# A change to a kernel

A Trainium2 kernel in raw Bass. Each change is traced through the code before it is run; then its result is given, and at the end why.

## The inputs

From the reference program:

~~~python
D_MODEL = 1024
BATCH = 1
SEQ = 512
DEPTH = 2
HEAD_DIM = 64
FOX_HEADS = 8
RET_HEADS = 8
FOX_WIDTH = FOX_HEADS * HEAD_DIM
RET_WIDTH = RET_HEADS * HEAD_DIM
EVEN_MIX_WIDTH = FOX_WIDTH + RET_WIDTH
FOX_Q_BLOCK = 128
RET_CHUNK = 128
EVEN_SIZES = (FOX_WIDTH, FOX_WIDTH, FOX_WIDTH, FOX_HEADS, RET_WIDTH, RET_WIDTH, RET_WIDTH, EVEN_MIX_WIDTH)
EVEN_IN = sum(EVEN_SIZES)
EVEN_SPLITS = tuple(int(v) for v in np.cumsum(EVEN_SIZES)[:-1])
NSA_HEADS = 16
NSA_KV_GROUPS = 4
NSA_HEADS_PER_GROUP = NSA_HEADS // NSA_KV_GROUPS
NSA_WIDTH = NSA_HEADS * HEAD_DIM
NSA_KV_WIDTH = NSA_KV_GROUPS * HEAD_DIM
N_BRANCH = 3
CMP_BLOCK = 32
CMP_STRIDE = 16
CMP_HIDDEN = 256
SLC_BLOCK = 64
SLC_TOPK = 16
WINDOW = 512
NSA_Q_BLOCK = 64
ODD_SIZES = (NSA_WIDTH,) + (NSA_KV_WIDTH,) * 6 + (NSA_HEADS * N_BRANCH, NSA_WIDTH)
ODD_IN = sum(ODD_SIZES)
ODD_SPLITS = tuple(int(v) for v in np.cumsum(ODD_SIZES)[:-1])
RMS_EPS = 1e-6
GN_EPS = 1e-5
NEG = -1e30
FORCE_BONUS = 1e6
def setup_inputs(seed=0):
    out = dict(first_inputs(seed))
    for name, value in second_inputs(seed + 1).items():
        if name != "x":
            out[name + "_2"] = value
    return out
def setup_inputs(seed=0):
    import zlib
    import numpy as np
    out = dict(_drawn_inputs(seed))
    spreads = {}
    factors = {'even_b_f': 3.383,
     'odd_b_gate': 4.829,
     'odd_pe_k': 8.0,
     'odd_pe_v': 2.674,
     'norm_mix_2': 3.634,
     'norm_mem_2': 23.878,
     'norm_ffn_2': 12.174,
     'hg_out_gain_2': 21.301,
     'sa_q_gain_2': 134.562,
     'sa_k_gain_2': 113.313,
     'mem_q_gain_2': 8.0,
     'mem_k_gain_2': 25.074}
    for name, (base, spread) in spreads.items():
        noise = np.random.default_rng([zlib.crc32(name.encode()), seed]).standard_normal(out[name].shape)
        drawn = base * np.exp(spread * noise) if base else spread * noise
        out[name] = __import__('jax').numpy.asarray(drawn.astype(out[name].dtype))
    for name, factor in factors.items():
        out[name] = (out[name] * factor).astype(out[name].dtype)
    return out
~~~

## The kernel

This version passes the check below. Parts that the changes do not touch are left out, as marked.

~~~python
from contextlib import ExitStack
import numpy as np
import concourse.bass as bass
from concourse import mybir
f32 = mybir.dt.float32
f32r = mybir.dt.float32r
bf16 = mybir.dt.bfloat16
u32 = mybir.dt.uint32
ALU = mybir.AluOpType
ACT = mybir.ActivationFunctionType
AX = mybir.AxisListType
P = 128
# ... lines 13 to 42 left out
FOX_UNITS, ODD_UNITS, MEM_UNITS, SA_UNITS = 16, 64, 8, 8
SEC_FIRST = FOX_UNITS + ODD_UNITS
SNAKE = ((0, 0), (0, 1), (1, 1), (1, 0)), ((0, 1), (0, 0), (1, 0), (1, 1))
# ... lines 46 to 61 left out
def step_width(s):
    return 2 * P if SEC_FIRST <= s < SEC_FIRST + MEM_UNITS else P * step_tile(s) + P
def rows_of(h):
    return slice(HD * h, HD * h + HD)
def program(nc, w, c, out):
    ctx = ExitStack()
    with ctx:
# ... lines 69 to 71 left out
        def sem(name):
            if name not in made:
                made[name] = ctx.enter_context(nc.semaphore(name))
            return made[name]
# ... lines 76 to 114 left out
        PSUM = sb(ctx, "pair_sums", [P, 4, 8])
        RSUM = sb(ctx, "one_over_sum", [P, 8])
# ... lines 117 to 235 left out
        A_P = sb(ov, "pair_probs", [P, 2, 2, T])
# ... lines 237 to 263 left out
        PS = ctx.enter_context(nc.psum_tensor("psum", [P, 8, 512], f32))
# ... lines 265 to 284 left out
        def probs_t(s, h):
            if s // 2 % 2 == 0:
                half = A_PT[:, h].rearrange("p a (b q) -> p (a b) q", b=2)
            elif s < SEC_FIRST:
# ... lines 289 to 293 left out
        def pair_t(p):
            return O_OT[p % 2][:, :] if p < SEC_FIRST // 4 else S_OT[:, p % 2, :]
        def half_free(eng, s):
            n = (s - FOX_UNITS) // 2
            if n >= 2:
                eng.wait_ge(sem("half_values"), n - 1)
            elif n >= 0:
                eng.wait_ge(sem("pair_values"), FOX_UNITS)
        def odd_source(i, n):
            first = SNAKE[i % 2][0][1]
            b = (0, 2 + first, 3 - first, 1)[n]
# ... lines 305 to 307 left out
        def _(sp):
# ... lines 309 to 360 left out
            for i in range(4):
                for gp in (0, 2) if i % 2 == 0 else (0, 1):
                    q = SNAKE[i % 2][gp][1]
                    if i:
                        before = 3 - [one for _, one in SNAKE[(i - 1) % 2]][::-1].index(q)
                        sp.wait_ge(sem("pair_max"), 2 * (FOX_UNITS + 16 * (i - 1) + 4 * before + 4))
# ... lines 367 to 399 left out
        def _(pool):
# ... lines 401 to 441 left out
            with nc.allow_non_contiguous_dma(reason="gain vectors, once"):
                for i, (name, first) in list(enumerate(GAINS))[1:]:
                    load(GAIN[:, i, first:NK], w[name][0].rearrange("(k p) -> p k", p=P), "const")
# ... lines 445 to 530 left out
            for p in range(16):
                i, gp = divmod(p, 4)
# ... lines 533 to 550 left out
            pool.wait_ge(rstd_ready, RSTD["sec"])
            nc.gpsimd.tensor_tensor(RN[:, NORMS["sec"], :], RN[:, NORMS["sec"], :], RN[:, NORMS["fin"], :],
                                    ALU.mult).then_inc(rstd_ready, 1)
            small_split(2)
            split_ahead("sa_i")
            pool.wait_ge(sem("small_done"), 3)
            load(MASKF[:, :], c["causal_f32"], "sa_tables")
            def index_adds(g):
                for n in range(3 * g, 3 * g + 3):
                    t, h = n // 8, n % 8
                    k = P * (t + 2)
                    pool.wait_ge(sem("index_relu"), n + 1)
                    if h:
                        before = RL[:, 0, 0:k] if h == 1 else SCO[:, t, 0:k]
                        nc.gpsimd.tensor_tensor(SCO[:, t, 0:k], before, RL[:, n % 2, 0:k], ALU.add).then_inc(
                            sem("index_added"), 2 if h == 1 else 1)
                        nc.gpsimd.drain()
            for g in range(2 * R):
                index_adds(g)
                split(CH["hg_f"] + R * (g // R + 1), 1, range(g % R, g % R + 1))
            load(G_R[:, :], c["scan_reset"], "scan_reset")
            nc.gpsimd.memset(G_A[:, :, :, :], 0.0).then_inc(sem("hg_zero"), 1)
            split(CH["sa_n"] + R, 1)
            pool.wait_ge(sem("hg_cumsum"), 1)
            load(G_M[:, :, :], c["tree_masks"], "sec_tables")
            split(CH["sa_n"] + 2 * R, 1)
            split(CH["hg_n"] + R, 1, range(2))
            pool.wait_ge(sem("mean_sa"), 1)
            power(RS[:, 0:56], SS[:, 0:56]).then_inc(sem("rstd_sa"), 1)
            split(CH["hg_n"] + R, 1, range(2, R))
            split(CH["hg_n"] + 2 * R, 1)
            pool.wait_ge(sem("mean_hgo"), 1)
            power(RS[:, 0:16], SS[:, 0:16]).then_inc(sem("rstd_hgo"), 1)
            split_around_norm("sec_out", "ffn")
            split_ahead("ffn_in")
            split(CH["ffn_out"] + R, 4)
            for r in range(2):
                pool.wait_ge(high_ready, CH["ffn_out"] + 5 * R + r + 1)
                nc.gpsimd.tensor_tensor(WL[:, r], RAW[:, r], WH[:, r].bitcast(f32),
                                        ALU.subtract).then_inc(split_ready, 1)
        @block.scalar
        def _(act):
            def split(n0, blocks, slots=range(R)):
                def body(i):
                    for r in slots:
                        act.wait_ge(raw_ready[r], 32 * (n0 // R + i + 1))
                        act.wait_ge(chunk_done, n0 + R * i + r + 1)
                        nc.scalar.activation(WH[:, r], RAW[:, r], ACT.Copy).then_inc(high_ready, 1)
                if blocks == 1:
                    body(0)
                else:
                    with act.Fori(0, blocks) as i:
                        body(i)
            def split_ahead(name):
                split(CH[name] + R, BLOCKS[name])
            def small_split(k):
                act.wait_ge(sem("small_loaded"), 16 * (k + 1))
                nc.scalar.activation(SMH[:, :, :], SMR[:, :, :], ACT.Copy).then_inc(sem("small_high"), 1)
            def split_around_norm(name, use, gain):
                first, after = ("sec", "fin") if use == "fin" else (use, use)
                split(CH[name] + R, 1)
                split(CH[name] + 2 * R, 1, range(1))
                features(first, gain, range(4))
                split(CH[name] + 2 * R, 1, range(1, R))
                for t in range(NT):
                    act.wait_ge(bank_free, 4 + OUT[name] + 4 + t + 1)
                    square(use, t, X[:, t, :], E_V[:, t, :])
                features(first, gain, range(4, NK))
                if use == "fin":
                    for t in range(NT):
                        act.wait_ge(sem("final_scaled"), t + 1)
                        square("sec", t, E_Z[:, t, :], E_Z[:, t, :])
            def square(use, t, src, dst):
                nc.scalar.activation(dst, src, ACT.Square, accum_out=RM[:, NORMS[use], t:t + 1]).then_inc(
                    squares_ready, 1)
            def features(use, gain, ks=range(NK)):
                for k in ks:
                    act.wait_ge(turned, AT[use] + k + 1)
                    g = 0 if gain == G_HG and k < 4 else k
                    scale = 1.0 if gain is None else GAIN[:, gain, g:g + 1]
# ... lines 631 to 639 stand in the diff
                        half_free(act, k)
                        nc.scalar.activation(probs_t(k, 1)[1], PS[:, 5, 0:n].rearrange("p (t q) -> p t q", q=P),
                                             ACT.Copy).then_inc(sem("pair_pt_b"), 1)
                    else:
                        if k >= 2:
                            act.wait_ge(sem("pair_values"), k - 1)
# ... lines 646 to 651 stand in the diff
                    act.wait_ge(sem("pair_max"), 2 * s + h + 1)
                    if s >= 2:
                        act.wait_ge(sem("pair_turned"), 2 * (s - 2) + h + 1)
                    nc.scalar.activation(A_P[:, s % 2, h, 0:n], PS[:, 2 * (s % 2) + h, 0:n], ACT.Exp,
                                         bias=PMAX[:, s % 4, h:h + 1],
# ... lines 657 to 662 stand in the diff
                nc.scalar.activation(WH[:, r], RAW[:, r], ACT.Copy).then_inc(high_ready, 1)
            def split_and_take(name, i, dst, between=None, func=ACT.Copy, norm=None):
                def take(j):
                    scale = 1.0 if norm is None else RN[:, NORMS[norm], j:j + 1]
                    nc.scalar.activation(dst[:, j, :], PS[:, j, :], func, scale=scale).then_inc(bank_free, 1)
                for r in range(R):
                    if between:
                        between(R * i + r)
                    if r == R - 1:
                        for j in range(3):
                            wait_out(act, name, i, j, False)
                            take(j)
                    high(CH[name] // R + 1, i, r)
                wait_out(act, name, i, 3, True)
                take(3)
            def sa_squares(c):
                heads = [(S_N, t, HD * h) for t in range(NT) for h in range(8)]
                heads += [(S_N, t, 768 + HD * h) for t in range(NT) for h in range(4)]
                heads += [(MEMKV, t, HD * h) for t in range(2) for h in range(4)]
                nc.scalar.drain()
                for n in range(14 * c, 14 * c + 14):
                    src, t, a = heads[n]
                    dummy = G_S[:, n % 14 // 4, n % 4 // 2, HD * (n % 2):HD * (n % 2) + HD]
                    last = nc.scalar.activation(dummy, src[:, t, a:a + HD], ACT.Square,
                                                accum_out=SS[:, n:n + 1])
                last.then_inc(sem("sa_squared"), 1)
            def sa_feature(k):
                act.wait_ge(sem("sa_turned"), k + 1)
                which, pair = divmod(k, 2)
                dst = (S_QK[:, pair, :], S_QK[:, 2 + pair, :], M_Q[:, pair, :], M_K[:, pair, :])[which]
                nc.scalar.activation(dst, PS[:, 4 + k % 4, 0:2 * P if which == 3 else T], ACT.Identity,
                                     scale=GAIN[:, 8 + which, 0:1]).then_inc(sem("sa_features"), 1)
            def relus(c):
                for n in range(3 * c, 3 * c + 3):
                    act.wait_ge(sem("index_ready"), n + 1)
                    if n >= 2:
                        act.wait_ge(sem("index_added"), n - 1)
                    k = P * (n // 8 + 2)
                    nc.scalar.activation(RL[:, n % 2, 0:k], PS[:, 4 + n % 4, 0:k], ACT.Relu).then_inc(
                        sem("index_free"), 1)
                    nc.scalar.drain()
                    nc.scalar.activation(RL[:, n % 2, 0:k], RL[:, n % 2, 0:k], ACT.Copy,
                                         scale=I_W[:, n // 8 + 1, n % 8:n % 8 + 1]).then_inc(sem("index_relu"), 1)
            act.dma_start(GROW[:, :], w["even_norm_g"][0].rearrange("(k p) -> k p", p=P)).then_inc(sem("first_gain"), 16)
            split(0, 1, range(1))
            act.wait_ge(sem("first_gain_taken"), 1)
            features("even", G_EVEN, range(4))
            split(0, 1, range(1, 2))
            features("even", G_EVEN, range(4, 6))
            split(0, 1, range(2, 3))
            features("even", G_EVEN, range(6, 8))
            for t in range(NT):
                square("even", t, X[:, t, :], E_V[:, t, :])
            split(0, 1, range(3, 4))
            act.wait_ge(sem("mem_loaded"), 16)
            for t in range(2):
                square("mem", t, H[:, t, :], H[:, 2 + t, :])
            small_split(0)
            split_ahead("even_qk")
            act.wait_ge(sem("const"), 16 * N_CONST)
            features("mem", G_MEM)
            act.wait_ge(sem("forget_abs"), 1)
            nc.scalar.activation(FO[:, :], FO[:, :], ACT.Exp, scale=-1.0)
            nc.scalar.drain()
            nc.scalar.activation(FO[:, :], FO[:, :], ACT.Ln, bias=1.0).then_inc(sem("forget_ln"), 1)
            split_ahead("even_v")
            split_ahead("mem")
            for i in range(2):
                split_and_take("even_z", i, E_Z[:, :, 512 * i:512 * i + 512], func=ACT.Silu, norm="even")
            def fox_high(p):
                if p >= 2:
                    act.wait_ge(sem("pair_scores"), 2 * (4 * (p - 2) + 4))
                nc.scalar.activation(F_K[0][:, p % 2, :], E_UT[:, 4 + p, :], ACT.Copy)
                nc.scalar.activation(F_Q[0][:, p % 2, :], E_UT[:, p, :], ACT.Copy).then_inc(sem("fox_high"), 1)
            for p in range(4):
                if p < 2:
                    fox_high(p)
                act.wait_ge(sem("ret_used"), 4 * p + 4)
                nc.scalar.activation(H[:, :, 512 + P * p:512 + P * p + P].rearrange("p t (h d) -> p h t d", d=HD),
                                     PS[:, 6 + p % 2, :].rearrange("p (h t d) -> p h t d", h=2, t=4),
                                     ACT.Copy).then_inc(sem("ret_taken"), 1)
            for s in range(FOX_UNITS + 2):
                pair_exp(s, 0, FOX_UNITS)
                p, t = divmod(s, 4)
                if t == 3 and p < 2:
                    fox_high(2 + p)
                if t == 3 and p < NT:
                    act.wait_ge(sem("gn_centered"), p + 1)
                    nc.scalar.activation(E_UT[:, 8 + p, :], H[:, p, 512:D], ACT.Square).then_inc(
                        sem("gn_squared"), 1)
            features("even_y", G_GN)
            split_around_norm("even_out", "odd", G_ODD)
            small_split(1)
            split(CH["odd_kv"] + R, 2)
            def cmp_high(i):
                if i:
                    act.wait_ge(chunk_done, R + CH["cmp_k"] + R)
                for ab in range(2):
                    act.wait_ge(sem("cmp_in"), 2 * i + ab + 1)
                    nc.scalar.activation(KS[0][:, ab, :], KIN[ab][:, :], ACT.Copy).then_inc(sem("cmp_high"), 1)
            def cmp_silu(i):
                act.wait_ge(chunk_done, R + CH[("cmp_k", "cmp_v")[i]] + R)
                nc.scalar.activation(HT[:, i, :], PS[:, 4 + i, 0:256], ACT.Silu).then_inc(sem("cmp_silu"), 1)
            def cmp_hidden(i):
                act.wait_ge(sem("cmp_hidden_zero"), 1)
                act.wait_ge(sem("cmp_hidden_turned"), i + 1)
                for h in range(2):
                    nc.scalar.activation(CHID[:, i, h, :, 0:CMP],
                                         PS[:, 6 + i, P * h:P * h + P].rearrange("p (g c) -> p g c", g=4)[:, :, 0:CMP],
                                         ACT.Copy).then_inc(sem("cmp_hidden"), 1)
            def cmp_exp(t):
                act.wait_ge(sem("cmp_shifted"), t + 1)
                nc.scalar.activation(SC[:, t % 2], SC[:, t % 2], ACT.Exp).then_inc(sem("cmp_exp"), 1)
            cmp_high(0)
            split(CH["odd_qa"], 1)
            act.wait_ge(sem("gate_sum"), 1)
            nc.scalar.activation(GATE[:, :, :], GATE[:, :, :], ACT.Sigmoid).then_inc(sem("gates"), 1)
            split(CH["cmp_k"], 2)
            cmp_silu(0)
            cmp_high(1)
            split(CH["cmp_v"], 1, range(1))
            cmp_hidden(0)
            split(CH["cmp_v"], 1, range(1, R))
            split(CH["odd_z"], 1)
            cmp_silu(1)
            def odd_high(i, n, scored):
                b, src = odd_source(i, n)
                act.wait_ge(sem("pair_scores"), 2 * scored)
                nc.scalar.activation(O_S[0][:, b, :], src, ACT.Copy).then_inc(sem("odd_high"), 1)
            def beside_z(n):
                if n == 1:
                    cmp_hidden(1)
                if n in (2, 4, 5, 6):
                    cmp_exp((2, 4, 5, 6).index(n))
                if n == 7:
                    act.wait_ge(chunk_done, R + CH["odd_z"] + R + 2)
                    for one in range(4):
                        odd_high(0, one, FOX_UNITS)
# ... lines 801 to 807 stand in the diff
                    for n in ((), (0,), (1,), (2, 3))[gp]:
                        odd_high(i + 1, n, FOX_UNITS + s + 1)
            features("odd_y", None)
            split_around_norm("odd_out", "fin", G_SEC)
            small_split(2)
            split_ahead("sa_i")
            act.wait_ge(sem("index_w_taken"), 1)
            for n in range(2 * R):
                relus(n)
                high(CH["hg_f"] // R + 1, n // R, n % R)
            NL = len(HALVES)
            def hg_exp(e):
                act.wait_ge(sem("hg_diff"), min(e, NL) + 1)
                buf = G_E[:, e % 2] if e <= NL else G_B[:, :, :]
                nc.scalar.activation(buf, buf, ACT.Exp).then_inc(sem("hg_exp"), 1)
            def beside_sa(n):
                if n == 1:
                    act.wait_ge(sem("hg_abs"), 1)
                    nc.scalar.activation(G_B[:, :, :], G_B[:, :, :], ACT.Exp, scale=-1.0)
                    nc.scalar.drain()
                    nc.scalar.activation(G_B[:, :, :], G_B[:, :, :], ACT.Ln, bias=1.0).then_inc(sem("hg_ln"), 1)
                if n == 2:
                    act.wait_ge(sem("hg_logf"), 1)
                    nc.scalar.activation(G_F[:, 4:8, :], G_F[:, 4:8, :], ACT.Sigmoid, scale=-1.0)
                    nc.scalar.activation(G_F[:, 0:4, :], G_F[:, 0:4, :], ACT.Silu).then_inc(sem("hg_qk"), 1)
                if n >= 4 and n < 7:
                    hg_exp(n - 4)
                if n == 4:
                    nc.scalar.activation(G_X[:, :, :], G_B[:, :, P - 1::P], ACT.Exp).then_inc(sem("hg_lasts"), 1)
                    nc.scalar.drain()
                if n in (5, 7):
                    sa_squares((n - 5) // 2)
            def beside_hg(n):
                if n in (0, 1):
                    sa_squares(2 + n)
                if n in (0, 1, 3, 4, 6, 7):
                    hg_exp(3 + (0, 1, 3, 4, 6, 7).index(n))
                if n in (5, 6):
                    for k in range(4 * n - 20, 4 * n - 16):
                        sa_feature(k)
            for i in range(2):
# ... lines 849 to 855 stand in the diff
                        act.wait_ge(sem("hg_taken"), h + 1)
                        nc.scalar.activation(G_F[:, h, :], PS[:, 4 + h, :], ACT.Square).then_inc(sem("hg_squared"), 1)
            features("sec_y", G_HG)
            split_around_norm("sec_out", "ffn", G_FFN)
            with act.Fori(0, BLOCKS["ffn_in"]) as i:
                def high(r, i=i):
                    act.wait_ge(raw_ready[r], 32 * ((CH["ffn_in"] + R) // R + i + 1))
                    act.wait_ge(chunk_done, CH["ffn_in"] + R + R * i + r + 1)
                    nc.scalar.activation(WH[:, r], RAW[:, r], ACT.Copy).then_inc(high_ready, 1)
                for r in range(R - 1):
                    high(r)
                for j in range(2):
                    act.wait_ge(sem("ffn_gate"), 2 + 2 * i + j + 1)
                    nc.scalar.activation(FT[:, j, :], FT[:, j, :], ACT.Silu).then_inc(sem("ffn_silu"), 1)
                for j in range(2):
                    if j:
                        high(R - 1)
                    act.wait_ge(sem("ffn_mul"), 2 * i + j + 1)
                    nc.scalar.activation(FH[:, bass.ds(2 * i + j, 1), :].rearrange("p a t -> p (a t)"),
                                         FT[:, j, :], ACT.Copy).then_inc(sem("hidden_high"), 1)
            split(CH["ffn_out"] + R, 4)
            for r in range(2):
                n = CH["ffn_out"] + 5 * R + r
                act.wait_ge(raw_ready[r], 32 * (n // R + 1))
                act.wait_ge(chunk_done, n + 1)
                nc.scalar.activation(WH[:, r], RAW[:, r], ACT.Copy).then_inc(high_ready, 1)
        @block.vector
        def _(dve):
            v = nc.vector
            dve.sem_inc(bank_free, 4)
            dve.sem_inc(sem("ffn_gate"), 2)
            dve.sem_inc(sem("ffn_up"), 2)
            def mean(use, nt=NT):
                u = NORMS[use]
                dve.wait_ge(squares_ready, SQUARED[use])
                v.tensor_scalar(RM[:, u, 0:nt], RM[:, u, 0:nt], 1.0 / D, RMS_EPS, ALU.mult, ALU.add).then_inc(
                    mean_ready, 1)
            def spread(n, use):
                dve.wait_ge(sem("spread"), n)
                v.tensor_copy(RB[use][:, :], PS[:, 5, :]).then_inc(sem("spread_taken"), 1)
                v.drain()
            def scaled(dst, bank, use, t=None):
                if t is None:
                    return v.tensor_tensor(dst, bank, RB[use][:, :], ALU.mult)
                return v.tensor_scalar(dst, bank, RN[:, NORMS[use], t:t + 1], None, ALU.mult)
            def features(use, gain, ks=range(NK)):
                for k in ks:
                    dve.wait_ge(act_high, AT[use] + k + 1)
                    g = 0 if gain == G_HG and k < 4 else k
                    scale = 1.0 if gain is None else GAIN[:, gain, g:g + 1]
                    n = 2 * P if use == "mem" else T
                    high, low = [MEMF[:, i, k, :] if use == "mem" else act_in(use, i, k) for i in range(2)]
                    v.scalar_tensor_tensor(low, PS[:, 4 + k % 4, 0:n], scale, high.bitcast(f32), ALU.mult,
                                           ALU.subtract).then_inc(act_low, 1)
            def take(name, dst, use, tokens):
                def body(i):
                    for j in range(4):
                        wait_out(dve, name, i, j, j == 3)
                        scaled(dst(i, j), PS[:, j, :], use, j if tokens else None).then_inc(bank_free, 1)
                if BLOCKS[name] == 1:
                    body(0)
                else:
                    with dve.Fori(0, BLOCKS[name]) as i:
                        body(i)
            def residual(name, use, gain):
                if use == "ffn":
                    dve.wait_ge(sem("x_back"), 16)
                first = "sec" if use == "fin" else use
                for i in range(2):
                    for j in range(4):
                        wait_out(dve, name, i, j, j == 3)
                        v.tensor_tensor(X[:, j, 512 * i:512 * i + 512], PS[:, j, :],
                                        X[:, j, 512 * i:512 * i + 512], ALU.add).then_inc(bank_free, 1)
                    if i == 0:
                        features(first, gain, range(4))
                if use == "fin":
                    v.drain()
                    for t in range(NT):
                        v.tensor_tensor(E_Z[:, t, :], X[:, t, :], FING[:, :], ALU.mult).then_inc(
                            sem("final_scaled"), 1)
                mean(use)
                features(first, gain, range(4, NK))
            def pair_step(s0, steps, s, take_pair):
                def maximum(h):
                    n = step_width(s)
                    bank = PS[:, 2 * (s % 2) + h, 0:n]
                    dve.wait_ge(sem("pair_scores"), 2 * s + h + 1)
                    if s0 == FOX_UNITS:
                        v.tensor_tensor_reduce(bank, bank, AB[SNAKE[(s - s0) // 16 % 2][s // 4 % 4][1]][:, h, T - n:T],
                                               -1.0, -NEG, ALU.add, ALU.min, PMAX[:, s % 4, h:h + 1]).then_inc(
                                                   sem("pair_max"), 1)
                        return
                    v.tensor_reduce(PMAX[:, s % 4, h:h + 1], bank, AX.X, ALU.max, negate=True).then_inc(
                        sem("pair_max"), 1)
                k = s - 2
                if s < s0 + steps:
                    if s0 == FOX_UNITS:
                        i, gp = divmod((s - s0) // 4, 4)
                        dve.wait_ge(sem(f"alibi{SNAKE[i % 2][gp][1]}"), 16 * (i + 1))
                    maximum(0)
                if s0 <= k < s0 + steps:
                    n = step_width(k)
                    dve.wait_ge(sem("pair_turned"), 2 * k + 1)
                    if k >= FOX_UNITS:
                        half_free(dve, k)
                        v.tensor_copy(probs_t(k, 0)[1], PS[:, 4, 0:n].rearrange("p (t q) -> p t q", q=P)).then_inc(
                            sem("pair_pt"), 1)
                    else:
                        if k >= 2:
                            dve.wait_ge(sem("pair_values"), k - 1)
# ... lines 966 to 982 stand in the diff
            def per_head(cols):
                return cols.rearrange("p (h t) -> p h t", h=2).unsqueeze(3).to_broadcast((P, 2, 4, HD))
            dve.wait_ge(sem("first_gain_turned"), 1)
            v.tensor_copy(GAIN[:, G_EVEN, :], PS[:, 7, 0:NK]).then_inc(sem("first_gain_taken"), 1)
            features("even", G_EVEN)
            mean("even")
            mean("mem", 2)
            spread(1, "even")
            for i in range(4):
                for j in range(4):
                    wait_out(dve, "even_qk", i, j, j == 3)
                    if i:
                        scaled(E_UT[:, 4 * i + j, :], PS[:, j, :], "even").then_inc(bank_free, 1)
                    else:
                        v.scalar_tensor_tensor(E_UT[:, j, :], PS[:, j, :], 0.125, RB["even"][:, :], ALU.mult,
                                               ALU.mult).then_inc(bank_free, 1)
            dve.wait_ge(sem("const"), 16 * N_CONST)
            v.tensor_tensor(GAIN[:, G_SEC, :], GAIN[:, G_SEC, :], GAIN[:, G_FIN, :], ALU.mult)
            for k in (8, 10):
                v.tensor_scalar(GAIN[:, k, 0:1], GAIN[:, k, 0:1], 0.125, None, ALU.mult)
            dve.wait_ge(sem("small_done"), 1)
            dve.wait_ge(sem("forget_bias"), 16)
            v.tensor_tensor(FL[:, :], PS[0:8, 4, :], RB["even"][0:8, :], ALU.mult).then_inc(sem("forget_taken"), 1)
            v.drain()
            features("mem", G_MEM)
            v.tensor_scalar(FL[:, :], FL[:, :], BF[:, :], None, ALU.add)
            v.drain()
            v.scalar_tensor_tensor(FO[:, :], FL[:, :], -1.0, FL[:, :], ALU.mult, ALU.max).then_inc(sem("forget_abs"), 1)
            dve.wait_ge(sem("forget_ln"), 1)
            v.scalar_tensor_tensor(FL[:, :], FL[:, :], 0.0, FO[:, :], ALU.min, ALU.subtract)
            v.drain()
            v.memset(FO[:, :], 1.0)
            v.drain()
            v.tensor_tensor_scan(FC[:, :], FO[:, :], FL[:, :], 0.0, ALU.mult, ALU.add)
            v.drain()
            v.tensor_copy(FB[:, 0, :], FC[:, :])
            v.drain()
            v.tensor_tensor(FO[:, :], FC[:, :], FB[:, 0, :], ALU.subtract)
            v.drain()
            v.tensor_copy(FB[:, 1, :], FO[:, :])
            v.drain()
            v.tensor_tensor(FC[:, :], FO[:, :], FB[:, 1, :], ALU.subtract)
            v.drain()
            v.tensor_copy(FB[:, 2, :], FC[:, :]).then_inc(sem("forget_parts"), 1)
            dve.wait_ge(rstd_ready, RSTD["even"])
            take("even_v", lambda i, j: E_V[:, j, bass.ds(512 * i, 512)], "even", True)
            dve.wait_ge(rstd_ready, RSTD["mem"])
            for j in range(2):
                wait_out(dve, "mem", 0, j, j == 1)
                scaled(MEMKV[:, j, :], PS[:, j, :], "mem", j).then_inc(bank_free, (1, 3)[j])
            for s in range(16):
                p, k = divmod(s, 4)
                n = T - P * k
                if k == 0:
                    dve.wait_ge(sem(f"ret_decay{p % 2}"), 16 * (p // 2 + 1))
                dve.wait_ge(sem("ret_scores"), s + 1)
                if s >= 2:
                    dve.wait_ge(sem("ret_used"), s - 1)
                v.tensor_tensor(A_P[:, s % 2, :, 0:n], PS[:, 2 * (s % 2):2 * (s % 2) + 2, 0:n], RD[p % 2][:, :, 0:n],
                                ALU.mult).then_inc(sem("ret_weighted"), 1)
            def fox_pair(p, values):
                v.tensor_tensor(H[:, :, P * p:P * p + P].rearrange("p t (h d) -> p h t d", d=HD), values,
                                per_head(RSUM[:, :]), ALU.mult).then_inc(sem("pair_done"), 1)
            dve.wait_ge(sem("ret_taken"), 4)
            for s in range(FOX_UNITS + 4):
                pair_step(0, FOX_UNITS, s, fox_pair)
                t = s // 4
                stat = SS[:, 8 * t:8 * t + 8]
                if t < NT and s % 4 == 0:
                    v.tensor_reduce(stat, H[:, t, 512:D].rearrange("p (h d) -> p h d", d=HD), AX.X, ALU.add)
                    v.drain()
                    v.tensor_scalar(stat, stat, 1.0 / HD, None, ALU.mult).then_inc(sem("gn_mean"), 1)
                t = s // 4 - 1
                stat = SS[:, 8 * t:8 * t + 8]
                if t >= 0 and s % 4 == 0:
                    dve.wait_ge(sem("gn_squared"), t + 1)
                    v.tensor_reduce(stat, E_UT[:, 8 + t, :].rearrange("p (h d) -> p h d", d=HD), AX.X, ALU.add)
                    v.drain()
                    v.tensor_scalar(stat, stat, 1.0 / HD, GN_EPS, ALU.mult, ALU.add).then_inc(sem("mean_gn"), 1)
            features("even_y", G_GN)
# ... lines 1063 to 1127 left out
            for step in range(NT + 2):
# ... lines 1129 to 1143 left out
                if 0 <= t < NT:
# ... lines 1145 to 1154 left out
                    v.reciprocal(CMX[:, t, 2, :], CMX[:, t, 1, :])
# ... lines 1156 to 1165 left out
            def odd_pair(p, values):
                i, gp = divmod(p - 4, 4)
                b, q = SNAKE[i % 2][gp]
                c0 = 3 * (4 * i + 2 * q) + 1 + b
                v.tensor_tensor(SCL[:, :].rearrange("p (h t) -> p h t", h=2),
                                RSUM[:, :].rearrange("p (h t) -> p h t", h=2),
# ... lines 1172 to 1176 left out
            for s in range(FOX_UNITS, FOX_UNITS + ODD_UNITS + 4):
                pair_step(FOX_UNITS, ODD_UNITS, s, odd_pair)
# ... lines 1179 to 1346 left out
            def sec_pair(p, values):
                at = 512 + P * ((p - SEC_FIRST // 4 + 2) % 4)
                v.tensor_tensor(H[:, :, at:at + P].rearrange("p t (h d) -> p h t d", d=HD), values,
                                per_head(RSUM[:, :]), ALU.mult).then_inc(sem("pair_done"), 1)
            for s in range(SEC_FIRST, SEC_FIRST + MEM_UNITS + SA_UNITS + 4):
                pair_step(SEC_FIRST, MEM_UNITS + SA_UNITS, s, sec_pair)
                u = s - SEC_FIRST
# ... lines 1354 to 1394 left out
        def _(pe):
# ... lines 1396 to 1409 left out
            def features(use, ks=range(NK), columns=None):
                src = X if use in ("even", "odd", "sec", "ffn") else H
                for k in ks:
# ... lines 1413 to 1420 left out
                    if use == "sec_y":
                        if k < 4:
                            pe.wait_ge(sem("hg_gated"), k + 1)
                        else:
                            pe.wait_ge(sem("pair_done"), SEC_FIRST // 4 + (3, 4, 1, 2)[k - 4])
# ... lines 1426 to 1452 left out
                    pe.wait_ge(sem("pair_probs"), 2 * (s - 1))
# ... lines 1454 to 1469 left out
                    pe.wait_ge(sem("pair_probs"), 2 * k + h + 1)
# ... lines 1471 to 1475 left out
                    last.then_inc(sem("pair_turned"), 1)
# ... lines 1477 to 1488 left out
            def half_values(n, value):
                s0 = FOX_UNITS + 2 * n
                p, late = s0 // 4, n % 2
                if not late:
                    pe.wait_ge(sem("pair_done"), p - 1)
                keys = 2 if SEC_FIRST <= s0 < SEC_FIRST + MEM_UNITS else 2 * late + 2
                for h in range(2):
                    pe.wait_ge(sem("pair_pt_b" if h else "pair_pt"), s0 + 2)
                for t in range(keys):
                    first = P if t and t == keys - 1 and keys == 2 * late + 2 and s0 not in range(
                        SEC_FIRST, SEC_FIRST + MEM_UNITS) else 0
                    for h in range(2):
                        last = mm(PS[rows_of(h), 6 + p % 2, 2 * P * late + first:2 * P * late + 2 * P], value(h, t),
                                  probs_t(s0, h)[0][:, t, first:2 * P], start=t == 0, stop=t == keys - 1,
                                  skip_group_check=True)
                last.then_inc(sem("half_values"), 1)
            def pair_back(p):
                pe.wait_ge(sem("pair_out"), p - FOX_UNITS // 4 + 1)
                for t in range(NT):
                    last = nc.tensor.transpose(PS[:, 6 + p % 2, P * t:P * t + P], pair_t(p)[:, P * t:P * t + P],
# ... lines 1509 to 1537 left out
            def project(name, tokens, use, first=0):
                if BLOCKS[name] - first == 1:
                    block_products(CH[name] + R * first, OUT[name] + 4 * first, tokens, use)
                else:
                    with pe.Fori(first, BLOCKS[name]) as i:
# ... lines 1543 to 1576 left out
            for s in range(18):
                p, k = divmod(s, 4)
# ... lines 1579 to 1587 left out
                if s >= 2:
                    p, k = divmod(s - 2, 4)
# ... lines 1590 to 1601 left out
            for s in range(FOX_UNITS + 3):
                p = s // 4
                if s < FOX_UNITS:
# ... lines 1605 to 1610 left out
                if 2 <= s < FOX_UNITS + 2:
# ... lines 1612 to 1715 left out
            for u in range(ODD_UNITS + 4):
                s = FOX_UNITS + u
                if u < ODD_UNITS:
# ... lines 1719 to 1727 left out
                if 2 <= u < ODD_UNITS + 2:
                    pair_turn(s - 2)
                if u >= 4 and u % 2 == 0:
                    i, gp = (u - 3) // 16, (u - 3) // 4 % 4
                    col = 256 * SNAKE[i % 2][gp][0] + HD * i
                    half_values(u // 2 - 2, lambda h, t, col=col: O_V[:, t, col:col + HD])
# ... lines 1734 to 1775 left out
            def sa_turn(k):
                which, pair = divmod(k, 2)
# ... lines 1778 to 1841 left out
            def sec_scores(s):
                p, q, n = s // 4 - SEC_FIRST // 4, step_tile(s), step_width(s)
                b = p % 2
                queries, keys = (M_Q[:, b, :], M_K[:, b, :]) if p < 2 else (S_QK[:, b, :], S_QK[:, 2 + b, :])
                pe.wait_ge(sem("pair_probs"), 2 * (s - 1))
# ... lines 1847 to 1857 left out
            def sec_value(k, h, t):
                p = k // 4 - SEC_FIRST // 4
# ... lines 1860 to 1863 left out
            for s in range(SEC_FIRST, SEC_FIRST + MEM_UNITS + SA_UNITS + 4):
                if s < SEC_FIRST + MEM_UNITS + SA_UNITS:
                    sec_scores(s)
                if SEC_FIRST + 2 <= s < SEC_FIRST + MEM_UNITS + SA_UNITS + 2:
                    if s == SEC_FIRST + 2:
                        pe.wait_ge(sem("hg_squared"), 2)
                    pair_turn(s - 2)
                if s == SEC_FIRST + 1:
                    hg_out()
                if s >= SEC_FIRST + 4 and s % 2 == 0:
                    if s == SEC_FIRST + 4:
                        pe.wait_ge(sem("hg_squared"), 4)
                    half_values((s - 4 - FOX_UNITS) // 2, lambda h, t, k=s - 4: sec_value(k, h, t))
                if s >= SEC_FIRST + 7 and s % 4 == 3:
# ... lines 1878 to 1959 left out
~~~

## The check

Each version is built for the chip and then run in the instruction-level simulator with its race detector on. The run must end, and the outputs must be finite and agree with the reference within bounds. A version can fail by a data race, a semaphore race, a deadlock, NaN or inf, wrong values, a read of memory that it has not written, or a refusal by the build. The simulator fills memory that was never written with NaN and refuses most reads of bytes that still belong to an earlier tile. The race detector takes semaphore waits and drains, with what follows from them, as order. Queue order serves between TensorE's matmuls and transposes, except in the row-tile case below; on another engine it does not order a compute instruction's write after an earlier compute instruction's read, whatever the distance. It also counts as data races, when nothing orders them, two engines on one PSUM bank and 32-partition quadrant, reads included; two matmuls from different row tiles of one tiling mode into one bank and quadrant; and two Pool instructions in which different Q7 cores both read or both write the same 16 partitions, the cores being counted from each operand's start partition. A wait on an engine's compute instruction covers its earlier compute instructions. Most reads of SBUF or PSUM bytes last written under another tensor's name are refused, padding included.

## Change 1, to the kernel above

~~~diff
--- before.py
+++ after.py
@@ -631,9 +631,14 @@
                     n = 2 * P if use == "mem" else T
                     dst = MEMF[:, 0, k, :] if use == "mem" else act_in(use, 0, k)
                     nc.scalar.activation(dst, PS[:, 4 + k % 4, 0:n], ACT.Identity, scale=scale).then_inc(act_high, 1)
+            def pair_copy(s, first):
+                p, last = divmod(s - 6, 4)
+                if first and s >= first + 6 and last == 0:
+                    act.wait_ge(sem("half_values"), 2 * (p - FOX_UNITS // 4) + 2)
+                    nc.scalar.activation(pair_t(p), PS[:, 6 + p % 2, :], ACT.Copy).then_inc(sem("pair_out"), 1)
             def pair_exp(s, first, last):
                 k = s - 2
-                if k >= first:
+                if first <= k < last:
                     act.wait_ge(sem("pair_turned"), 2 * k + 2)
                     n = step_width(k)
                     if k >= FOX_UNITS:
@@ -646,6 +651,7 @@
                         nc.scalar.activation(A_PT[:, k % 2, 1, 0:n], PS[:, 5, 0:n], ACT.Copy).then_inc(
                             sem("pair_pt_b"), 1)
                 if s >= last:
+                    pair_copy(s, first)
                     return
                 p, t, n = s // 4, step_tile(s), step_width(s)
                 for h in range(2):
@@ -657,6 +663,7 @@
                                          scale=-1.0 if FOX_UNITS <= s < SEC_FIRST else 1.0,
                                          accum_out=PSUM[:, p % 4, 4 * h + t:4 * h + t + 1]).then_inc(
                                              sem("pair_probs"), 1)
+                pair_copy(s, first)
             def high(block, i, r):
                 act.wait_ge(raw_ready[r], 32 * (block + i + 1))
                 act.wait_ge(chunk_done, R * block + R * i + r + 1)
@@ -801,7 +808,7 @@
             for i in range(2):
                 split_and_take("odd_z", i, O_Z[:, :, 512 * i:512 * i + 512], beside_z, ACT.Silu, "odd")
             act.wait_ge(sem("cmp_taken"), 2 * NT)
-            for s in range(ODD_UNITS + 2):
+            for s in range(ODD_UNITS + 3):
                 pair_exp(FOX_UNITS + s, FOX_UNITS, SEC_FIRST)
                 i, gp, t = s // 16, s // 4 % 4, s % 4
                 if t == 3 and i < 3 and gp:
@@ -849,7 +856,7 @@
                 split_and_take("sa_n", i, S_N[:, :, 512 * i:512 * i + 512], beside_sa, ACT.Identity, "sec")
             for i in range(2):
                 split_and_take("hg_n", i, G_N[:, :, 512 * i:512 * i + 512], beside_hg, (ACT.Identity, ACT.Silu)[i], "sec")
-            for s in range(SEC_FIRST, SEC_FIRST + MEM_UNITS + SA_UNITS + 2):
+            for s in range(SEC_FIRST, SEC_FIRST + MEM_UNITS + SA_UNITS + 3):
                 pair_exp(s, SEC_FIRST, SEC_FIRST + MEM_UNITS + SA_UNITS)
                 if s == SEC_FIRST + 1:
                     for h in range(4):
@@ -966,17 +973,13 @@
                         v.tensor_copy(A_PT[:, k % 2, 0, 0:n], PS[:, 4, 0:n]).then_inc(sem("pair_pt"), 1)
                 if s < s0 + steps:
                     maximum(1)
-                p, last = divmod(s - 6, 4)
-                if s0 and s >= s0 + 6 and last == 0:
-                    dve.wait_ge(sem("half_values"), 2 * (p - FOX_UNITS // 4) + 2)
-                    v.tensor_copy(pair_t(p), PS[:, 6 + p % 2, :]).then_inc(sem("pair_out"), 1)
                 p, last = divmod(s - 7, 4)
                 if s >= s0 + 7 and last == 0:
-                    v.reciprocal(RSUM[:, :], PSUM[:, p % 4, :])
                     if s0:
                         dve.wait_ge(sem("pair_back"), p - FOX_UNITS // 4 + 1)
                     else:
                         dve.wait_ge(sem("pair_values"), 4 * p + 4)
+                    v.reciprocal(RSUM[:, :], PSUM[:, p % 4, :])
                     v.drain()
                     order = "p (t h d) -> p h t d" if s0 else "p (h t d) -> p h t d"
                     take_pair(p, PS[:, 6 + p % 2, :].rearrange(order, h=2, t=4))
~~~

### Trace

1. The diff, in order.
 - Hunk 1 adds ACT `pair_copy(s, first)`: reads PS bank 6+p%2, writes `pair_t(p)`, waits `half_values`, increments `pair_out`. It also narrows the guard to `first <= k < last`.
 - Hunk 2 calls `pair_copy` when `s >= last`, before the return.
 - Hunk 3 calls it after both exps otherwise.
 - Hunks 4 and 5 lengthen the ACT loops from +2 to +3 (odd, sec).
 - Hunk 6 removes the DVE copy with its `half_values` wait and `pair_out` increment, and moves `v.reciprocal(RSUM…)` below the `pair_back`/`pair_values` wait.

2. Trip counts, odd. ACT runs s=16..82. The copy fires at s=22 (p=4), 26, …, 82 (p=19): 16 copies, in order, with thresholds 2·(p−4)+2 = 2, 4, …, 32. PE runs `half_values(u // 2 - 2)` at even u: u=4 gives n=0, u=6 gives n=1 (count 2), u=66 gives n=31 (count 32). PE loops to u=67. At s=80 and 81, k=78 and 79 pass the guard; at s=82, k=80 fails `k < 80`, so no wait for a unit 80 turn is added.

3. Trip counts, sec. s=80..98; copies at 86, 90, 94, 98 for p=20..23, thresholds 34..40. PE's `(s-4-FOX_UNITS)//2` gives n=33 at s=86 (count 34) and n=39 at s=98 (count 40). Total `pair_out` is 20, and `pair_back(23)` needs 23−4+1=20. Fox has first=0, so `if first and` never fires; its range keeps k at most 15. The other code in the ACT odd loop is inert at s=66, since i=4 fails `i < 3`.

4. Does ACT blocking in `pair_copy` close a cycle with PE? Take p=4, s=22. ACT first copies k=20, then does exp(22), then waits for count 2. PE step 22 needs exp(20) for `pair_turn(20)`, then `half_values(1)` waits `pair_pt` and `pair_pt_b` for s0+2=20, that is units through 19. Those were copied by ACT and DVE in step 21. PE therefore needs nothing that follows ACT's copy. The printed scores wait, `2 * (s - 1)`, asks for exps through s−2. Exp(22) needs DVE maxima of step 22, which DVE gives without `pair_out`.

5. Does the next stage cycle? In sec, `pair_back(p)` is on PE at s=4p+7 and needs ACT's copy at 4p+6. DVE step 4p+7 issues both maxima before waiting `pair_back`, so exp(4p+7) is not starved. The following `half_values` of pair p+1 at 4p+8 waits `pair_done` p, met by DVE's pair p−1 at 4p+3. The odd loop's `pair_back` call is left out, but its dependencies are the same `pair_out` count. At the tail, ACT s=98 waits PE s=98, which wants `pair_pt` 96 from step 97. No cycle appears.

6. Is the ACT read of bank 6+p%2 ordered against every other user? The writes: both halves of pair p, ended by the awaited `half_values`. The next write into that bank is `pair_back(p)`, behind `pe.wait_ge(sem("pair_out"), …)`. DVE reads it after `pair_back`. The earlier DVE read, of pair p−2, precedes the first half through `pe.wait_ge(sem("pair_done"), p - 1)`. Pair p+1 uses the other bank. The Trainium skill's PSUM page says engines must be kept apart by bank and quadrant, and those semaphores do it. In sec, ACT's hg squares of banks 6 and 7 precede via `hg_squared` 4 at s=84.

7. Who else touches `pair_t(p)`? The reader of the former content is PE's transpose for p−2, queued well before the `half_values` matmul whose increment ACT awaits, and a wait on an engine's compute instruction covers its earlier compute instructions. For first use over an older overlay, the awaited matmul itself waited DVE's `pair_pt` at step 4p+5 and ACT's `pair_pt_b`. ACT thus inherits nearly all that DVE knew, its own older reads included. The bytes keep the same name. `O_OT[p % 2][:, :]` and `S_OT[:, p % 2, :]` take the same 512 columns as `PS[:, 6 + p % 2, :]`; ScalarE may read PSUM and write SBUF, so the operand is legal.

8. Which order left DVE with the removed wait? One concern is the reciprocal's read of `PSUM[:, p % 4, :]`, filled by ACT accumulators. It now follows `pair_back`, which follows `pair_out` on ACT at 4p+6, after all four units' exps. The overwrite comes from exps of pair p+4, behind `pair_max` issued by DVE long after.

9. RSUM: could its write race with the read in `take_pair(p-1)`, at step 4p+3, on the same DVE queue? Queue order does not serve there. In the last pair no `pair_turned` wait comes after k=4p+3, and that unit's maximum(0) and maximum(1) precede the step-4p+3 read. A link is `pair_pt` of k=4p+3, issued at step 4p+5 after that read; `half_values` late waits 4p+4, ACT waits `half_values`, PE waits `pair_out`, DVE waits `pair_back`. The reciprocal sits below that wait, so the read is ordered. The same chain covers SCL in `odd_pair`. For middle pairs, `pair_turned` for k=4p+5 also covers it.

10. Fox: the reciprocal moves below `dve.wait_ge(sem("pair_values"), 4 * p + 4)`, with only that wait passed over. It gains order and loses none; `v.drain()` still separates it from its reader.

11. Other DVE work between 4p+6 and 4p+7: the transposed-probability copies keep `half_free(dve, k)`, and the maxima keep `pair_scores`. Some sec statements at lines 1354–1394 are left out; nothing printed there uses the removed wait. After the loops, DVE's last `pair_back` wait carries the ACT copy and PE transposes with it, so later work stays ordered.

12. ACT neighbours: A_P slots are guarded by `pair_turned` before each exp, and `pair_copy` touches none of them. The copy leaves values unchanged, so numbers do not move.

13. Forecast: no fault found. The riskiest access is the RSUM rewrite for the last pair after DVE lost `half_values`; it is closed by `dve.wait_ge(sem("pair_back"), p - FOX_UNITS // 4 + 1)` now standing above the reciprocal. The residual doubt is the unprinted sec code on DVE. The change should pass.

Verdict before the run: it passes the check (chance of passing: 91 in 100).

### Result

The version passed the check. It also gave the right result on a Trainium2 chip.

## Why change 1 passed

A near version failed with a data race:

~~~text
RaceCondition: Single-core race (core 0)
READ(pair_sums) without proper synchronization with prior op WRITE(pair_sums) which is Activation instruction #447, but this READ is only synchronized with Activation instructions through #446.
Prior Instruction I-2389 : ACT Activation wait:S[pair_turned]>=156 out=[dt.float32@pair_probs_set+1536:[[2048, 128], [1, 384]], dt.float32@pair_sums_set+30:[[32, 128], [1, 1]]] in=[dt.float32@psum_set+1536:[[4096, 128], [1, 384]], dt.float32@pair_minus_max_set+7:[[8, 128], [1, 1]], -1, 0] func=ActivationFunctionType.Exp  update:S[pair_probs]++1
[cut]
~~~

From that version to this one:

~~~diff
--- before.py
+++ after.py
@@ -976,9 +976,9 @@
                 p, last = divmod(s - 7, 4)
                 if s >= s0 + 7 and last == 0:
-                    v.reciprocal(RSUM[:, :], PSUM[:, p % 4, :])
                     if s0:
                         dve.wait_ge(sem("pair_back"), p - FOX_UNITS // 4 + 1)
                     else:
                         dve.wait_ge(sem("pair_values"), 4 * p + 4)
+                    v.reciprocal(RSUM[:, :], PSUM[:, p % 4, :])
                     v.drain()
                     order = "p (t h d) -> p h t d" if s0 else "p (h t d) -> p h t d"
~~~

The weak spot is DVE's `v.reciprocal(RSUM[:, :], PSUM[:, p % 4, :])`. It reads sums that ACT's exps write through `accum_out`. Before the change, in the odd and sec loops, DVE's own wait on `half_values` at step 4p+6 covered all four units of pair p. That wait went to ACT with the copy.

For a middle pair, DVE's `pair_turned` wait for k=4p+5 still covers them. For the last pair of a loop no such k exists. The last `pair_turned` wait is `2 * k + 1` with k=4p+3, which covers head 0 of the last unit and not head 1.

The near version's message names that write. `S[pair_turned]>=156` gives s=79, h=1. `pair_sums` offset 30 is row 3, column 6, so p=19 (p%4=3), h=1, t=2. Being synchronized only through #446 fits cover for head 0 alone.

In this version the reciprocal stands below `dve.wait_ge(sem("pair_back"), p - FOX_UNITS // 4 + 1)`. PE's `pair_back` waits `pair_out`, which ACT increments after both exps of units through 4p+3, so the read is ordered.

The deciding rule is in the check's text: semaphore waits, with what follows from them, count as order, and a wait on an engine's compute instruction covers its earlier compute instructions.

The trace in hindsight. The forecast was right. Step 8 decided it: the reciprocal's read of `PSUM[:, p % 4, :]` "now follows `pair_back`, which follows `pair_out` on ACT at 4p+6". Step 13 put the RSUM rewrite first, while the near run stopped on the PSUM read that step 8 had closed; step 9 had the mechanism, the missing later `pair_turned` wait in the last pair. Whether RSUM would also be reported in the near version is not run. Steps 5 and 11 leaned on left-out lines (the odd loop's `pair_back` call, DVE's sec statements); the pass settles these for the simulator, and the correct chip result agrees.

To carry over. When work moves to another engine together with its semaphore wait, list every later read and write on the old engine that the wait also covered. Check the last trip of the loop, where the waits of later units no longer stand in for it.
